# A change to a kernel

A Trainium2 kernel in Tile. Each change is traced through the code before it is run; then its result is given, and at the end why.

## The inputs

From the reference program:

~~~python
D_MODEL = 2048
BATCH = 1
SEQ = 256
DEPTH = 1
CHUNK = 64
N_MEM = 256
LN_EPS = 1e-5
ALPHA = (2 * DEPTH) ** 0.25
BETA = (8 * DEPTH) ** -0.25
D_LRU = D_MODEL
LRU_HEADS = 16
LRU_HEAD_DIM = D_LRU // LRU_HEADS
CONV_WIDTH = 4
LRU_C = 8.0
D_RWKV = D_MODEL
RWKV_HEAD_DIM = 64
RWKV_HEADS = D_RWKV // RWKV_HEAD_DIM
D_DECAY_LORA = 96
D_AAA_LORA = 96
D_GATE_LORA = 256
GN_EPS = 64e-5
D_RWKV_IN = 3 * D_RWKV + D_DECAY_LORA + D_AAA_LORA + D_GATE_LORA
N_IN = 2 * D_LRU + D_RWKV_IN + 2 * D_MODEL
XATTN_HEADS = 4
XATTN_HEAD_DIM = D_MODEL // XATTN_HEADS
D_FF = -(-(8 * D_MODEL) // (3 * 256)) * 256
kernel_name = 'hybrid_rglru_rwkv7_deepnorm_encoder'
_first_inputs = setup_inputs
~~~

The reference program's inputs, by name, type and shape:

~~~text
x: float32 [1, 256, 2048]
mem: float32 [1, 256, 2048]
ln_in_g: float32 [2048]
ln_in_b: float32 [2048]
w_in: float32 [1, 2048, 14784]
conv_w: float32 [1, 4, 2048]
conv_b: float32 [1, 2048]
lru_wa: float32 [1, 16, 128, 128]
lru_ba: float32 [1, 16, 128]
lru_wx: float32 [1, 16, 128, 128]
lru_bx: float32 [1, 16, 128]
lru_lambda: float32 [1, 2048]
rw_mu: float32 [1, 6592]
rw_w0: float32 [1, 2048]
rw_wB: float32 [1, 96, 2048]
rw_a0: float32 [1, 2048]
rw_aB: float32 [1, 96, 2048]
rw_gB: float32 [1, 256, 2048]
rw_kk: float32 [1, 2048]
rw_ka: float32 [1, 2048]
rw_rk: float32 [1, 32, 64]
rw_gn_g: float32 [1, 2048]
rw_gn_b: float32 [1, 2048]
w_out: float32 [1, 2048, 2048]
ln1_g: float32 [1, 2048]
ln1_b: float32 [1, 2048]
xa_wq: float32 [1, 2048, 2048]
xa_wk: float32 [1, 2048, 2048]
xa_wv: float32 [1, 2048, 2048]
xa_wo: float32 [1, 2048, 2048]
ln2_g: float32 [1, 2048]
ln2_b: float32 [1, 2048]
ffn_wg: float32 [1, 2048, 5632]
ffn_wu: float32 [1, 2048, 5632]
ffn_wd: float32 [1, 5632, 2048]
ln3_g: float32 [1, 2048]
ln3_b: float32 [1, 2048]
~~~

## The kernel

This version passes the check below.

~~~python
import math
from contextlib import ExitStack, contextmanager
from functools import partial
import numpy as np
import concourse.bass as bass
import concourse.tile as tile
from concourse import mybir
from concourse._compat import with_exitstack
F32 = mybir.dt.float32
F32R = mybir.dt.float32r
AF = mybir.ActivationFunctionType
ALU = mybir.AluOpType
AX = mybir.AxisListType
PSUM = bass.MemoryType.PSUM
P = 128
T = 256
D = 2048
NK = D // P
DFF = 5632
NF = DFF // P
NMEM = 256
XH = 4
XD = D // XH
NT = 16
NG = 4
DR = (7, 10)
PACE = (20, 28, 28, 16)
NB0, NB1 = 3, 5
XP, CP = 4, 5
ALPHA = float(2.0 ** 0.25)
LN_EPS = 1e-5
GN_EPS = 64e-5
CDEC = math.exp(-0.5)
_VEC = ["conv0", "conv1", "conv2", "conv3", "conv_b", "ba", "bx", "lam", "mu_r", "mu_k", "mu_v",
        "k_k", "k_a", "r_k", "gn_g", "gn_b", "g0", "b0", "g1", "b1", "g2", "b2"]
VO = {n: 16 * i for i, n in enumerate(_VEC)}
VO["mu_l"] = 16 * len(_VEC)
NV = VO["mu_l"] + 4
@with_exitstack
def trunk(ctx, tc, x, memT, vec, rows, consts, lruw, loraw, w_in, w_out, wq, wk, wv, wo, wgu, wd, out,
          dbg=None):
    nc = tc.nc
    dbg = dbg or {}
    def dump(name, t):
        if name in dbg:
            nc.gpsimd.dma_start(dbg[name], t)
    tc.cur_priority = 1000000
    units = [0]
    @contextmanager
    def stream(late=0):
        keep = tc.cur_priority
        tc.cur_priority = 64 * units[0] + late
        try:
            yield
        finally:
            tc.cur_priority = keep
    @contextmanager
    def ahead():
        keep = tc.cur_priority
        tc.cur_priority = 0
        try:
            yield
        finally:
            tc.cur_priority = keep
    waiting = []
    def defer(n, fn):
        waiting.append([n, fn])
    def passed(ins):
        for w in waiting:
            w[0] -= 1
        due = [w for w in waiting if w[0] <= 0]
        waiting[:] = [w for w in waiting if w[0] > 0]
        for w in due:
            with tc.issue_after(ins):
                w[1]()
    def flush():
        while waiting:
            waiting.pop(0)[1]()
    base = ctx.enter_context(tc.tile_pool(name="base", bufs=1))
    raws = ctx.enter_context(tc.tile_pool(name="raws", bufs=4))
    splits = ctx.enter_context(tc.tile_pool(name="splits", bufs=3))
    accs = [None]
    joins = [None]
    joins[0] = ctx.enter_context(tc.tile_pool(name="joins", bufs=2))
    dram = ctx.enter_context(tc.tile_pool(name="dram", bufs=1, space=bass.MemoryType.DRAM))
    vt = base.tile([P, NV], F32, name="vt")
    ct = base.tile([P, 768], F32, name="ct")
    ident = ct[:, 0:128]
    ones_blk = ct[:, 128:256]
    cmask = ct[:, 256:512]
    gmask = ct[:, 512:768].rearrange("p (o n) -> p o n", o=1)
    smask = ones_blk
    def col(name, i):
        return vt[:, VO[name] + i: VO[name] + i + 1]
    nlam = base.tile([P, 16], F32, name="nlam")
    epsl = base.tile([P, 2], F32, name="epsl")
    nc.vector.memset(epsl[:, 0:1], LN_EPS)
    nc.vector.memset(epsl[:, 1:2], GN_EPS)
    omu = base.tile([P, 52], F32, name="omu")
    oka = base.tile([P, 16], F32, name="oka")
    sp8 = base.tile([P, 16], F32, name="sp8")
    nsp8 = base.tile([P, 16], F32, name="nsp8")
    def softplus_consts(sp):
        lam = vt[:, VO["lam"]:VO["lam"] + 16]
        e = sp.tile([P, 16], F32, name="sp_e")
        z = sp.tile([P, 16], F32, name="sp_z")
        z2 = sp.tile([P, 16], F32, name="sp_z2")
        acc = sp.tile([P, 16], F32, name="sp_acc")
        nc.vector.tensor_scalar(nlam, lam, -1.0, None, ALU.mult)
        nc.vector.tensor_tensor(e, lam, nlam, ALU.max)
        nc.scalar.activation(e, e, AF.Exp, scale=-1.0)
        nc.vector.tensor_scalar(z, e, 2.0, None, ALU.add)
        nc.vector.reciprocal(z2, z)
        nc.vector.tensor_tensor(z, e, z2, ALU.mult)
        nc.vector.tensor_tensor(z2, z, z, ALU.mult)
        nc.vector.tensor_scalar(acc, z2, 1.0 / 19.0, 1.0 / 17.0, ALU.mult, ALU.add)
        for n in (15, 13, 11, 9, 7, 5, 3, 1):
            nc.vector.tensor_tensor(acc, acc, z2, ALU.mult)
            nc.vector.tensor_scalar(acc, acc, 1.0 / n, None, ALU.add)
        nc.vector.tensor_tensor(acc, acc, z, ALU.mult)
        nc.vector.tensor_scalar(acc, acc, 16.0, None, ALU.mult)
        nc.vector.tensor_scalar(z, nlam, 0.0, 8.0, ALU.max, ALU.mult)
        nc.vector.tensor_tensor(sp8, acc, z, ALU.add)
        nc.vector.tensor_scalar(nsp8, sp8, -1.0, None, ALU.mult)
    def split_half(src, hf):
        units[0] += 1
        with stream():
            raw = raws.tile([P, 1024], F32, name="raw")
            nc.sync.dma_start(raw, src[:, hf * 1024:(hf + 1) * 1024])
        with stream(16):
            h = splits.tile([P, 1024], F32R, name="wh")
            nc.scalar.copy(h, raw)
            l = splits.tile([P, 1024], F32R, name="wl")
            nc.vector.tensor_tensor(l, raw, h.bitcast(F32), ALU.subtract)
        return h, l
    both, keep = {}, []
    def wstat(src, xh, xl, acc):
        for hf in range(2):
            h, l = split_half(src, hf)
            for kk in range(8):
                k = hf * 8 + kk
                w = h[:, kk * P:(kk + 1) * P]
                nc.tensor.matmul(acc, w, both[id(xh[k])], start=(k == 0), stop=False)
            for kk in range(8):
                k = hf * 8 + kk
                mm = nc.tensor.matmul(acc[:, 0:T], l[:, kk * P:(kk + 1) * P], xh[k], start=False,
                                      stop=(k == 15))
            passed(mm.ins)
    def new_acc():
        return accs[0].tile([P, 512], F32, name="acc")
    def wtile(src, xh, xl, out=None):
        a = new_acc()
        wstat(src, xh, xl, a)
        with stream(32):
            t = joins[0].tile([P, T], F32, name="jl")
            nc.scalar.copy(t, a[:, T:2 * T])
            if out is None:
                out = joins[0].tile([P, T], F32, name="js")
            nc.vector.tensor_tensor(out, a[:, 0:T], t, ALU.add)
        return out
    def xstat(srcs, xh, xl):
        pt = [new_acc(), new_acc()]
        n = len(srcs)
        for u, src in enumerate(srcs):
            for hf in range(2):
                h, l = split_half(src, hf)
                first = u == 0 and hf == 0
                last = u == n - 1 and hf == 1
                for tt in range(2):
                    ts = slice(tt * P, (tt + 1) * P)
                    for kk in range(2):
                        k = u * 4 + hf * 2 + kk
                        w = h[:, kk * 512:(kk + 1) * 512]
                        nc.tensor.matmul(pt[tt], xh[k][:, ts], w, start=(first and kk == 0), stop=False)
                        nc.tensor.matmul(pt[tt], xl[k][:, ts], w, start=False, stop=False)
                    for kk in range(2):
                        k = u * 4 + hf * 2 + kk
                        nc.tensor.matmul(pt[tt], xh[k][:, ts], l[:, kk * 512:(kk + 1) * 512],
                                         start=False, stop=(last and kk == 1))
        return pt
    def split_to(src, h, l):
        nc.scalar.copy(h, src)
        nc.vector.tensor_tensor(l, src, h.bitcast(F32), ALU.subtract)
    def pair(pool, name, tag):
        t = pool.tile([P, 2 * T], F32R, name=name, tag=tag)
        h = t[:, 0:T]
        both[id(h)] = t
        keep.append(h)
        return h, t[:, T:2 * T]
    def pair_tiles(pool, n, tag):
        ps = [pair(pool, f"{tag}{k}", f"{tag}{k}") for k in range(n)]
        return [h for h, _ in ps], [l for _, l in ps]
    def ln_stats(st, pre, tt, nb):
        nc.vector.bn_stats(st[:, tt, nb, :], pre[:, tt, nb * 512:(nb + 1) * 512])
    def ln_rstd(small, st, tt):
        mv = small.tile([P, 2], F32, name="mv", tag=f"mv{tt}")
        nc.vector.bn_aggr(mv, st[:, tt])
        rs = small.tile([P, 1], F32, name="rs", tag=f"rs{tt}")
        nc.scalar.activation(rs, mv[:, 1:2], AF.Sqrt, bias=epsl[:, 0:1])
        nc.vector.reciprocal(rs, rs)
        nm = small.tile([P, 1], F32, name="nm", tag=f"nm{tt}")
        nc.vector.tensor_scalar(nm, mv[:, 0:1], rs, -1.0, ALU.mult, ALU.mult)
        return mv, rs, nm
    def load_sqrt(small):
        w = small.tile([P, 1], F32, name="warm")
        return nc.scalar.activation(w, epsl[:, 0:1], AF.Sqrt)
    def layer_norm(pre, st, gname, bname, psum, xh, xl, small, tags):
        mom = [ln_rstd(small, st, tt) for tt in range(2)]
        for nb in range(4):
            for tt in range(2):
                mv, rs, nm = mom[tt]
                s = pre[:, tt, nb * 512:(nb + 1) * 512]
                if tt == 0:
                    nc.vector.tensor_scalar(s, s, mv[:, 0:1], rs, ALU.subtract, ALU.mult)
                else:
                    nc.scalar.activation(s, s, AF.Identity, scale=rs, bias=nm)
            for k in range(4 * nb, 4 * nb + 4):
                pt = psum.tile([P, 512], F32, name="lnt", tag="mix")
                for tt in range(2):
                    nc.tensor.transpose(pt[:, tt * P:(tt + 1) * P], pre[:, tt, k * P:(k + 1) * P], ident)
                full = small.tile([P, T], F32, name="lnfull", tag=tags[k % len(tags)])
                if k % 4 == 1:
                    nc.scalar.activation(full, pt[:, 0:T], AF.Identity, scale=col(gname, k), bias=col(bname, k))
                else:
                    nc.vector.tensor_scalar(full, pt[:, 0:T], col(gname, k), col(bname, k), ALU.mult, ALU.add)
                nc.scalar.copy(xh[k], full)
                eng = nc.gpsimd if k % 4 == 3 else nc.vector
                eng.tensor_tensor(xl[k], full, xh[k].bitcast(F32), ALU.subtract)
    def affine_rows(pre, gi, name):
        with tc.tile_pool(name=name, bufs=2) as pool:
            for nb in range(8):
                s = slice(nb * 256, (nb + 1) * 256)
                gb = pool.tile([P, 2, 256], F32, name="gb")
                for n in range(2):
                    nc.scalar.dma_start(gb[:, n, :], rows[gi + n:gi + n + 1, s].broadcast_to([P, 256]))
                for tt in range(2):
                    nc.vector.tensor_tensor(pre[:, tt, s], pre[:, tt, s], gb[:, 0, :], ALU.mult)
                    nc.vector.tensor_tensor(pre[:, tt, s], pre[:, tt, s], gb[:, 1, :], ALU.add)
    h0_d = dram.tile([P, 2, 2048], F32, name="h0_d")
    xTh, xTl = pair_tiles(base, NK, "xT")
    ya_d = [dram.tile([P, T], F32, name=f"ya_d{k}") for k in range(NT)]
    k_d = [dram.tile([P, T], F32, name=f"k_d{k}") for k in range(NB1)]
    y_d = [dram.tile([P, T], F32, name=f"y_d{k}") for k in range(NT)]
    at = ExitStack()
    with ExitStack() as mx:
        rp = mx.enter_context(tc.tile_pool(name="recps", bufs=3, space=PSUM))
        mp = mx.enter_context(tc.tile_pool(name="mixps", bufs=3, space=PSUM))
        accs[0] = mx.enter_context(tc.tile_pool(name="accs", bufs=2, space=PSUM))
        wk1 = mx.enter_context(tc.tile_pool(name="wk1", bufs=1, side="right"))
        bx = ExitStack()
        boot = bx.enter_context(tc.tile_pool(name="boot", bufs=1))
        def mps():
            return mp.tile([P, 512], F32, name="mix", tag="mix")
        def rps():
            return rp.tile([P, 512], F32, name="rec", tag="rec")
        xt = boot.tile([P, 2, 2048], F32, name="xt")
        st = wk1.tile([P, 2, 4, 6], F32, name="st")
        with ahead():
            mraw = []
            for hf in range(2):
                tc.cur_priority = 65 + hf
                m = boot.tile([P, 8, T], F32, name=f"mraw{hf}")
                for q in range(2):
                    nc.sync.dma_start(m[:, 4 * q:4 * q + 4], memT[:, 8 * hf + 4 * q:8 * hf + 4 * q + 4, :])
                mraw.append(m)
        tc.cur_priority = 64 * XP + 1
        for tt in range(2):
            for hf in range(2):
                cs = slice(hf * 1024, (hf + 1) * 1024)
                nc.sync.dma_start(xt[:, tt, cs], x[tt * P:(tt + 1) * P, cs])
        tc.cur_priority = 64 * CP + 2
        nc.sync.dma_start(vt, vec)
        nc.sync.dma_start(ct, consts)
        tc.cur_priority = 1001000
        mTh, mTl = pair_tiles(boot, NK, "m")
        for k in range(NK):
            src = mraw[k // 8][:, k % 8, :]
            nc.scalar.copy(mTh[k], src)
            eng = nc.gpsimd if k % 4 == 3 else nc.vector
            eng.tensor_tensor(mTl[k], src, mTh[k].bitcast(F32), ALU.subtract)
        def early_key(k):
            kr = boot.tile([P, T], F32, name="kr", bufs=2)
            wtile(wk[k], mTh, mTl, out=kr)
            nc.sync.dma_start(k_d[k], kr)
        for k in range(NB0):
            early_key(k)
        for tt in range(2):
            for nb in range(4):
                ln_stats(st, xt, tt, nb)
        layer_norm(xt, st, "g0", "b0", mp, xTh, xTl, wk1, ("A", "B", "kkn", "kf"))
        for nb in range(4):
            s = slice(nb * 512, (nb + 1) * 512)
            nc.scalar.dma_start(h0_d[:, :, s], xt[:, :, s])
        for k in range(NB0, NB1):
            early_key(k)
        nc.vector.tensor_scalar(omu[:, 0:48], vt[:, VO["mu_r"]:VO["mu_r"] + 48], -1.0, 1.0, ALU.mult, ALU.add)
        nc.vector.tensor_scalar(omu[:, 48:52], vt[:, VO["mu_l"]:VO["mu_l"] + 4], -1.0, 1.0, ALU.mult, ALU.add)
        nc.vector.tensor_scalar(oka, vt[:, VO["k_a"]:VO["k_a"] + 16], -1.0, 1.0, ALU.mult, ALU.add)
        softplus_consts(wk1)
        bx.close()
        gx = ExitStack()
        grp = gx.enter_context(tc.tile_pool(name="grp", bufs=1, reuse_waits="tile"))
        rhsz = [grp.tile([P, 512], F32, name=f"rhsz{j}") for j in range(2)]
        for b in rhsz:
            nc.gpsimd.memset(b, 0.0)
        x1z = grp.tile([P, 2, 16, 32], F32, name="x1z")
        nc.gpsimd.memset(x1z, 0.0)
        zz = grp.tile([P, 2, 16, 32], F32, name="zz")
        nc.gpsimd.memset(zz, 0.0)
        ymat = grp.tile([P, 16, 64], F32, name="ymat")
        nc.gpsimd.memset(ymat, 0.0)
        dtg = grp.tile([P, 4, 4, 65], F32, name="dtg")
        nc.gpsimd.memset(dtg[:, :, :, 0:1], 1.0)
        def shifted(acc, mu_c, omu_c, out_t):
            with stream(32):
                nc.scalar.activation(out_t, acc, AF.Copy, scale=omu_c)
                nc.vector.scalar_tensor_tensor(out_t[:, 1:T], acc[:, 0:T - 1], mu_c, out_t[:, 1:T],
                                               ALU.mult, ALU.add)
        lo = [grp.tile([P, T], F32, name=f"lo{j}") for j in range(4)]
        for j in range(4):
            a = wtile(w_in[j], xTh, xTl)
            shifted(a, vt[:, VO["mu_l"] + j:VO["mu_l"] + j + 1], omu[:, 48 + j:49 + j], lo[j])
            if j == 0:
                nc.scalar.activation(lo[j], lo[j], AF.Tanh)
            if j < 2:
                nc.gpsimd.memset(lo[j][96:97, :], 1.0)
            else:
                nc.scalar.activation(lo[j], lo[j], AF.Sigmoid)
        def decay_rates(g, jp, rates):
            if jp == 0:
                rates.append(grp.tile([P, 4, T], F32, name="avg"))
                rates.append(grp.tile([P, 4, T], F32, name="evg"))
            avg, evg = rates
            lw = wk1.tile([P, 2, 2, P], F32, name="lw")
            nc.gpsimd.dma_start(lw, loraw[2 * g + jp, :, 0:2])
            for n, dst in ((0, evg), (1, avg)):
                ps = mps()
                for jj in range(2):
                    nc.tensor.matmul(ps[:, jj * T:(jj + 1) * T], lw[:, n, jj, :], lo[n], start=True, stop=True)
                nc.scalar.activation(dst[:, 2 * jp:2 * jp + 2], ps.rearrange("p (j t) -> p j t", j=2), AF.Sigmoid)
            for j in range(2 * jp, 2 * jp + 2):
                nc.vector.tensor_tensor_scan(evg[:, j], cmask, evg[:, j], 0.0, ALU.mult, ALU.add)
        def decay_exps(avg, evg):
            dm = grp.tile([P, 4, 4], F32, name="dm", bufs=2)
            ev4 = evg.rearrange("p j (c t) -> p j c t", c=4)
            for j in range(4):
                nc.scalar.activation(dtg[:, j, :, 1:65], ev4[:, j], AF.Exp, scale=-CDEC)
            nc.vector.tensor_copy(dm, dtg[:, :, :, 64])
            nc.scalar.activation(evg, evg, AF.Exp, scale=CDEC)
            return avg, evg, dm
        def rwkv_group(g, pace, avg, evg, dm):
            kkr = grp.tile([P, 4, 4, P], F32, name="kkr")
            gt = grp.tile([P, 4, 2, 4, P], F32, name="gt")
            bkt = grp.tile([P, 4, 4, P], F32, name="bkt")
            sv = grp.tile([P, 4, 512], F32, name="sv")
            yb = wk1.tile([P, 4, T], F32, name="yb", bufs=2)
            scr = dram.tile([2, 2, 16, 32, 32], F32, name="scr", bufs=2)
            scx = dram.tile([2, 2, 16, 16, 2, 32], F32, name="scx", bufs=2)
            nc.gpsimd.memset(sv[64:128, 0::2, :], 0.0)
            nc.gpsimd.memset(sv[0:64, 1::2, :], 0.0)
            for j in range(4):
                i = 4 * g + j
                u = 4 + 3 * i
                fs = slice(j * P, (j + 1) * P)
                tile_stage(g, j, i, u, fs, avg[:, j], evg[:, j], dtg[:, j], kkr[:, j], bkt, sv, yb, gt)
            def chain():
                recurrence(g, kkr, gt, bkt, sv, dm, yb, scr, scx, pace)
            defer(3, chain)
            return yb
        def halves(tl):
            b = tl.rearrange("p c n -> p (c n)").rearrange("p (a n) -> p a n", a=2)
            return b[:, :, 0:64], b[:, :, 192:256], b[:, :, 64:192]
        def parity(tl):
            v = tl.rearrange("p (c t) -> p c t", c=4)
            return v[:, 0::2], v[:, 1::2]
        def tile_stage(g, j, i, u, fs, av, ev, dt, kr, bkt, sv, yb, gt):
            z = {}
            q = {}
            def key_direction():
                zk = z["k"]
                sq = wk1.tile([P, T], F32, name="sq", tag="A")
                nc.scalar.activation(sq, zk, AF.Square, scale=col("k_k", i))
                ps = mps()
                nc.tensor.matmul(ps[:, 0:T], ones_blk, sq, start=True, stop=True)
                nrm = wk1.tile([P, T], F32, name="nrm", tag="B")
                nc.scalar.activation(nrm, ps[:, 0:T], AF.Sqrt)
                nc.vector.tensor_scalar(nrm, nrm, 1e-12, None, ALU.max)
                nc.vector.reciprocal(nrm, nrm)
                kkn = wk1.tile([P, T], F32, name="kkn")
                nc.vector.scalar_tensor_tensor(kkn, zk, col("k_k", i), nrm, ALU.mult, ALU.mult)
                nc.vector.tensor_tensor(halves(kr)[2].rearrange("p a (b t) -> p a b t", b=2),
                                        kkn.rearrange("p (a b t) -> p a b t", a=2, b=2),
                                        dt[:, :, 0:64].rearrange("p (a b) t -> p a b t", a=2), ALU.mult)
                bk = wk1.tile([P, 4, P], F32, name="bk", bufs=2)
                ae = wk1.tile([P, T], F32, name="ae", tag="B")
                nc.vector.tensor_tensor(ae, av, ev, ALU.mult)
                ba, bb, bc = halves(bk)
                nc.vector.tensor_tensor(bc, kkn.rearrange("p (a n) -> p a n", a=2),
                                        ae.rearrange("p (a n) -> p a n", a=2), ALU.mult)
                kf = wk1.tile([P, T], F32, name="kf")
                nc.vector.tensor_scalar(kf, av, col("k_a", i), oka[:, i:i + 1], ALU.mult, ALU.add)
                nc.vector.tensor_tensor(kf, kf, zk, ALU.mult)
                k0, k1 = parity(kf)
                e0, e1 = parity(ev)
                nc.vector.tensor_tensor(ba, k0, e0, ALU.mult)
                nc.vector.tensor_tensor(bb, k1, e1, ALU.mult)
                q["bk"], q["kf"] = bk, kf
            def receptance():
                ra, rb, _ = halves(kr)
                r0, r1 = parity(z["r"])
                nc.vector.tensor_tensor(ra, r0, dt[:, 0::2, 1:65], ALU.mult)
                nc.vector.tensor_tensor(rb, r1, dt[:, 1::2, 1:65], ALU.mult)
                q["rkf"] = wk1.tile([P, T], F32, name="rkf", tag="A")
                nc.vector.scalar_tensor_tensor(q["rkf"], z["r"], col("r_k", i), q["kf"], ALU.mult, ALU.mult)
            def values():
                ps = mps()
                for a in range(2):
                    nc.tensor.transpose(ps[:, a * P:(a + 1) * P], z["v"][:, a * P:(a + 1) * P], ident)
                psv = ps[:, 0:T].rearrange("p (a n) -> p a n", a=2)
                nc.scalar.copy(sv[0:64, 0::2, fs], psv[0:64])
                nc.scalar.copy(sv[64:128, 1::2, fs], psv[64:128])
                ps = mps()
                nc.tensor.matmul(ps[:, 0:T], ones_blk, q["rkf"], start=True, stop=True)
                nc.vector.tensor_tensor(yb[:, j, :], ps[:, 0:T], z["v"], ALU.mult)
            def key_rows():
                ps = mps()
                for c in range(4):
                    nc.tensor.transpose(ps[:, c * P:(c + 1) * P], q["bk"][:, c, :], ident)
                nc.scalar.copy(bkt[:, j], ps.rearrange("p (c n) -> p c n", c=4))
            def products():
                pt = [mps(), mps()]
                for c in range(4):
                    for hh in range(2):
                        rows = slice(64 * hh, 64 * hh + 64)
                        nc.tensor.matmul(pt[hh][:, c * P:(c + 1) * P], q["bk"][rows, c, :], kr[rows, c, :],
                                         start=True, stop=True)
                for hh in range(2):
                    ps = pt[hh]
                    nc.vector.tensor_tensor(gt[:, j, hh].rearrange("p (a b) n -> p a (b n)", a=2),
                                            ps.rearrange("p (a n) -> p a n", a=2),
                                            gmask.broadcast_to([P, 2, 256]), ALU.mult)
            for nm, n in (("k", 1), ("r", 0), ("v", 2)):
                a = wtile(w_in[u + n], xTh, xTl)
                z[nm] = wk1.tile([P, T], F32, name=f"z{nm}", bufs=2)
                shifted(a, col("mu_" + nm, i), omu[:, 16 * n + i:16 * n + i + 1], z[nm])
                if nm == "k":
                    defer(2, key_direction)
                elif nm == "r":
                    defer(1, receptance)
            defer(1, values)
            defer(2, key_rows)
            defer(3 if j == 3 else 4, products)
        def recurrence(g, kkr, gt, bkt, sv, dm, yb, scr, scx, pace):
            gi = gt.rearrange("p i h c n -> p (i h) c n")
            for pr in range(2):
                q = 64 * (1 - pr)
                for b in range(2):
                    r0 = q + 32 * b
                    with ahead():
                      nc.sync.dma_start(
                        scr[b, pr].rearrange("(i a) s t -> s i a t", a=2),
                        gi[r0:r0 + 32, :, pr::2, r0:r0 + 32])
            al = grp.tile([P, 32, 32], F32, name="al", tag="t4")
            for jh in range(2):
                with ahead():
                  nc.sync.dma_start(al[64 * jh:64 * jh + 64],
                                    scr.rearrange("b p i s t -> (b p i) s t"))
            xi = grp.tile([P, 16, 32], F32, name="xi", tag="t2a")
            pd = grp.tile([P, 16, 32], F32, name="pd", tag="t2b")
            nc.vector.memset(al.rearrange("p s t -> p (s t)")[:, 0:1024:33], -1.0)
            nc.vector.memset(xi, 0.0)
            xf = xi.rearrange("p j t -> p (j t)")
            nc.vector.memset(xf[0:64, 0:512:34], 1.0)
            nc.vector.memset(xf[64:128, 1:512:34], 1.0)
            for t in range(1, 32):
                nj = t // 2 + 1
                nc.vector.tensor_tensor(pd[:, 0:nj, 0:t + 1], xi[:, 0:nj, 0:t + 1],
                                        al[:, 0:t + 1, t].rearrange("p (o s) -> p o s", o=1)
                                        .broadcast_to([P, nj, t + 1]), ALU.mult)
                nc.vector.tensor_reduce(xi[:, 0:nj, t], pd[:, 0:nj, 0:t + 1], AX.X, ALU.add, negate=True)
            with ahead():
                for jh in range(2):
                    nc.sync.dma_start(scx[:, :, :, :, jh, :].rearrange("b p i j t -> (b p i) j t"),
                                      xi[64 * jh:64 * jh + 64])
                for b in range(2):
                    for pr in range(2):
                        r0 = 64 * (1 - pr) + 32 * b
                        nc.sync.dma_start(ymat[r0:r0 + 32, :, 32 * b:32 * b + 32],
                                          scx[b, pr].rearrange("i j h t -> (j h) i t"))
            defer(pace, partial(chunk_steps, g, kkr, gt, bkt, sv, dm, yb, gi))
        def chunk_steps(g, kkr, gt, bkt, sv, dm, yb, gi):
            for pr in range(2):
                q = 64 * (1 - pr)
                nc.vector.transpose(x1z[q:q + 32, pr], ymat[q:q + 32, :, 0:32])
            psz = rps()
            for pr in range(2):
                q = 64 * (1 - pr)
                for it in range(16):
                    lhsT = gi[:, it // 2, (it % 2) * 2 + pr, q + 32:q + 64]
                    nc.tensor.matmul(psz[q + 32:q + 64, it * 32:(it + 1) * 32], lhsT, x1z[:, pr, it, :],
                                     start=True, stop=True, skip_group_check=True)
            for pr in range(2):
                q = 64 * (1 - pr)
                nc.scalar.copy(zz[q + 32:q + 64, pr].rearrange("p i t -> p (i t)"), psz[q + 32:q + 64, :])
            psy = rps()
            for pr in range(2):
                q = 64 * (1 - pr)
                for it in range(16):
                    nc.tensor.matmul(psy[q:q + 32, it * 32:(it + 1) * 32], zz[:, pr, it, :], ymat[:, it, 32:64],
                                     start=True, stop=True, skip_group_check=True)
            for pr in range(2):
                q = 64 * (1 - pr)
                nc.vector.tensor_scalar(ymat[q:q + 32, :, 32:64],
                                        psy[q:q + 32, :].rearrange("p (i t) -> p i t", i=16), -1.0, None, ALU.mult)
            dump(f"ymat{g}", ymat)
            smat = grp.tile([P, 512], F32, name="smat", tag="t2a")
            ott = grp.tile([P, 2, 512], F32, name="ott", tag="t4")
            ot = [ott[:, a] for a in range(2)]
            for c in range(4):
                pp = c % 2
                p0, q0 = 64 * pp, 64 * (1 - pp)
                pso = rps()
                first = True
                if c > 0:
                    for j in range(4):
                        nc.tensor.matmul(pso[:, j * P:(j + 1) * P], kkr[:, j, c, :], smat[:, j * P:(j + 1) * P],
                                         start=first, stop=False, skip_group_check=True)
                        first = False
                for h in range(8):
                    hs = slice(h * 64, (h + 1) * 64)
                    nc.tensor.matmul(pso[q0:q0 + 64, hs], gi[:, h, c, q0:q0 + 64], sv[:, c, hs],
                                     start=(c == 0 and h == 0), stop=False, skip_group_check=True)
                rz = rhsz[pp]
                nc.scalar.copy(rz[q0:q0 + 64, :], pso[q0:q0 + 64, :])
                pss = rps()
                for h in range(8):
                    hs = slice(h * 64, (h + 1) * 64)
                    nc.tensor.matmul(pss[q0:q0 + 64, hs], ymat[:, h * 2 + c // 2, :], rz[:, hs],
                                     start=True, stop=True, skip_group_check=True)
                nc.vector.tensor_scalar(sv[q0:q0 + 64, c, :], pss[q0:q0 + 64, :], -1.0, None, ALU.mult)
                if c < 3:
                    dms = grp.tile([P, 512], F32, name="dms")
                    for j in range(4):
                        nc.gpsimd.tensor_scalar(dms[:, j * P:(j + 1) * P], smask, dm[:, j, c:c + 1], None, ALU.mult)
                    psn = rps()
                    for j in range(4):
                        nc.tensor.matmul(psn[:, j * P:(j + 1) * P], bkt[:, j, c, :], sv[:, c, j * P:(j + 1) * P],
                                         start=True, stop=True, skip_group_check=True)
                    if c == 0:
                        nc.vector.tensor_tensor(smat, psn, dms, ALU.mult)
                    else:
                        nc.vector.tensor_tensor(smat, psn, smat, ALU.add)
                        nc.vector.tensor_tensor(smat, smat, dms, ALU.mult)
                for h in range(8):
                    hs = slice(h * 64, (h + 1) * 64)
                    nc.tensor.matmul(pso[p0:p0 + 64, hs], gi[:, h, c, p0:p0 + 64], sv[:, c, hs],
                                     start=(c == 0 and h == 0), stop=(h == 7), skip_group_check=True)
                nc.scalar.copy(ot[c // 2][p0:p0 + 64, :], pso[p0:p0 + 64, :])
            for a in range(2):
                o3 = ot[a].rearrange("p (h v) -> p h v", h=8)
                sm = wk1.tile([P, 8], F32, name="gsm")
                nc.vector.tensor_reduce(sm, o3, AX.X, ALU.add)
                nc.vector.tensor_scalar(sm, sm, 1.0 / 64.0, None, ALU.mult)
                nc.vector.tensor_tensor(o3, o3, sm.rearrange("p (h o) -> p h o", o=1).broadcast_to([P, 8, 64]),
                                        ALU.subtract)
                sqo = grp.tile([P, 512], F32, name="sqo", tag="t2b")
                nc.scalar.activation(sqo, ot[a], AF.Square)
                vr = wk1.tile([P, 8], F32, name="gvr")
                nc.vector.tensor_reduce(vr, sqo.rearrange("p (h v) -> p h v", h=8), AX.X, ALU.add)
                nc.scalar.activation(vr, vr, AF.Sqrt, scale=1.0 / 64.0, bias=epsl[:, 1:2])
                rv = wk1.tile([P, 8], F32, name="grv")
                nc.vector.reciprocal(rv, vr)
                nc.vector.tensor_tensor(o3, o3, rv.rearrange("p (h o) -> p h o", o=1).broadcast_to([P, 8, 64]),
                                        ALU.mult)
            for j in range(4):
                i = 4 * g + j
                fs = slice(j * P, (j + 1) * P)
                lw = wk1.tile([P, 2, P], F32, name="lwg", bufs=2)
                nc.gpsimd.dma_start(lw, loraw[i // 2, :, 2:4, i % 2])
                ps = rps()
                for a in range(2):
                    last = nc.tensor.transpose(ps[:, a * P:(a + 1) * P], ot[a][:, fs], ident)
                on = wk1.tile([P, T], F32, name="on", tag="A")
                nc.scalar.activation(on, ps[:, 0:T], AF.Identity, scale=col("gn_g", i), bias=col("gn_b", i))
                nc.vector.tensor_tensor(on, on, yb[:, j, :], ALU.add)
                ps = rps()
                with tc.issue_after(last.ins):
                    for a in range(2):
                        nc.tensor.matmul(ps[:, 0:T], lw[:, a, :], lo[2 + a], start=(a == 0), stop=(a == 1))
                nc.vector.tensor_tensor(yb[:, j, :], on, ps[:, 0:T], ALU.mult)
            dump(f"yb{g}", yb)
        evac = [None]
        def lru_pair(i0, late=None):
            st = []
            def recurrent_gates(i, uc, lrw):
                ps = mps()
                for n in range(2):
                    nc.tensor.matmul(ps[:, n * T:(n + 1) * T], lrw[:, n, :], uc, start=True, stop=True)
                rr = wk1.tile([P, T], F32, name="rr", bufs=2)
                nc.scalar.activation(rr, ps[:, 0:T], AF.Sigmoid, bias=col("ba", i))
                ii = wk1.tile([P, T], F32, name="ii", bufs=2)
                nc.scalar.activation(ii, ps[:, T:2 * T], AF.Sigmoid, bias=col("bx", i))
                nc.vector.tensor_tensor(ii, ii, uc, ALU.mult)
                th = wk1.tile([P, T], F32, name="th", bufs=2)
                nc.scalar.activation(th, rr, AF.Tanh, scale=sp8[:, i:i + 1])
                st.append((i, rr, ii, th))
            for i in (i0, i0 + 1):
                lrw = wk1.tile([P, 2, P], F32, name="lrw", bufs=2)
                nc.gpsimd.dma_start(lrw, lruw[:, i])
                ua = wk1.tile([P, T], F32, name="ur", tag="ge", bufs=2)
                wtile(w_in[52 + 3 * i], xTh, xTl, out=ua)
                uc = wk1.tile([P, T], F32, name="uc", bufs=2)
                with stream(32):
                    evac[0] = nc.scalar.activation(uc, ua, AF.Identity, scale=col("conv3", i),
                                                   bias=col("conv_b", i))
                    for s in (1, 2, 3):
                        nc.vector.scalar_tensor_tensor(uc[:, s:T], ua[:, 0:T - s], col(f"conv{3 - s}", i),
                                                       uc[:, s:T], ALU.mult, ALU.add)
                defer(4, partial(recurrent_gates, i, uc, lrw))
            gates = []
            for i in (i0, i0 + 1):
                ga = wtile(w_in[53 + 3 * i], xTh, xTl)
                ge = wk1.tile([P, T], F32, name="ge", bufs=2)
                with stream(32):
                    nc.scalar.activation(ge, ga, AF.Square, scale=math.sqrt(0.044715))
                    nc.vector.scalar_tensor_tensor(ge, ge, 1.0, ga, ALU.add, ALU.mult)
                    nc.scalar.activation(ge, ge, AF.Sigmoid, scale=2.0 * math.sqrt(2.0 / math.pi))
                    nc.vector.tensor_tensor(ge, ge, ga, ALU.mult)
                gg = wtile(w_in[54 + 3 * i], xTh, xTl)
                sa = wk1.tile([P, T], F32, name="sa", bufs=2)
                with stream(32):
                    last = nc.scalar.activation(sa, gg, AF.Sigmoid)
                nc.vector.tensor_tensor(sa, sa, ge, ALU.mult)
                gates.append(sa)
            with tc.issue_after(last.ins):
                for i, rr, ii, th in st:
                    nc.scalar.activation(rr, rr, AF.Exp, scale=nsp8[:, i:i + 1])
                if late is not None:
                    late()
            for i, rr, ii, th in st:
                a2 = wk1.tile([P, T], F32, name="a2", tag="sb", bufs=2)
                nc.scalar.activation(a2, rr, AF.Square)
                nc.vector.scalar_tensor_tensor(th, a2, 1.0, th, ALU.add, ALU.mult)
            def scans():
                with tc.issue_after(evac[0].ins):
                    for i, rr, ii, th in st:
                        nc.scalar.activation(th, th, AF.Sqrt)
                for (i, rr, ii, th), sa in zip(st, gates):
                    nc.vector.tensor_tensor(ii, ii, th, ALU.mult)
                    nc.vector.tensor_tensor_scan(th, rr, ii, 0.0, ALU.mult, ALU.add)
                    nc.vector.tensor_tensor(sa, th, sa, ALU.mult)
                    nc.sync.dma_start(ya_d[i], sa)
                    dump(f"ya{i}", sa)
            defer(5, scans)
        def gate_group(g, yb):
            for j in range(4):
                i = 4 * g + j
                gb = wtile(w_in[100 + i], xTh, xTl)
                sb = wk1.tile([P, T], F32, name="sb", bufs=2)
                with stream(32):
                    nc.scalar.activation(sb, gb, AF.Sigmoid)
                nc.vector.tensor_tensor(sb, sb, yb[:, j, :], ALU.mult)
                yr = wk1.tile([P, T], F32, name="yar", bufs=2)
                with ahead():
                    nc.gpsimd.dma_start(yr, ya_d[i])
                nc.vector.tensor_tensor(yr, sb, yr, ALU.add)
                if g < NG - 1:
                    with ahead():
                        nc.sync.dma_start(y_d[i], yr)
                else:
                    split_to(yr, yh[i], yl[i])
                dump(f"y{i}", yr)
        prev = None
        rates = []
        for jp in range(2):
            decay_rates(0, jp, rates)
        for g in range(NG):
            yb = rwkv_group(g, PACE[g], *(rates if g else decay_exps(*rates)))
            if prev is not None:
                gate_group(g - 1, prev)
            if g < NG - 1:
                rates, full = [], []
                defer(DR[0], partial(decay_rates, g + 1, 0, rates))
                defer(DR[1], partial(decay_rates, g + 1, 1, rates))
                lru_pair(4 * g)
                lru_pair(4 * g + 2, late=lambda: full.append(decay_exps(*rates)))
                rates = full[0]
            prev = yb
        lru_pair(NT - 4)
        gx.close()
        mid = ctx.enter_context(tc.tile_pool(name="mid", bufs=1, reuse_waits="tile"))
        hres = mid.tile([P, 2, 2048], F32, name="hres")
        ap1 = at.enter_context(tc.tile_pool(name="attn1", bufs=1, reuse_waits="tile"))
        yh, yl = pair_tiles(ap1, NK, "A")
        yload = []
        for k in range(NT - 4):
            yr = ap1.tile([P, T], F32, name="yr", tag=f"B{k}")
            nc.gpsimd.dma_start(yr, y_d[k])
            yload.append(yr)
        lru_pair(NT - 2)
        flush()
        for k in range(NT - 4):
            split_to(yload[k], yh[k], yl[k])
        gate_group(NG - 1, prev)
    mp = ctx.enter_context(tc.tile_pool(name="mps2", bufs=4, reuse_waits="tile", space=PSUM))
    accs[0] = ctx.enter_context(tc.tile_pool(name="accs2", bufs=4, reuse_waits="tile", space=PSUM))
    def residual(nb, pt, st):
        for tt in range(2):
            s = hres[:, tt, nb * 512:(nb + 1) * 512]
            nc.vector.scalar_tensor_tensor(s, s, ALPHA, pt[tt], ALU.mult, ALU.add)
            ln_stats(st, hres, tt, nb)
    with at:
        ap_ = at.enter_context(tc.tile_pool(name="attn", bufs=1, reuse_waits="tile"))
        sm_ = at.enter_context(tc.tile_pool(name="attns", bufs=1, reuse_waits="tile"))
        for nb in range(4):
            s = slice(nb * 512, (nb + 1) * 512)
            nc.gpsimd.dma_start(hres[:, :, s], h0_d[:, :, s])
        affine_rows(hres, 0, "gb0")
        dump("h0", hres)
        st = ap_.tile([P, 2, 4, 6], F32, name="st1")
        for nb in range(4):
            pt = xstat([w_out[nb, u] for u in range(4)], yh, yl)
            residual(nb, pt, st)
        dump("pre1", hres)
        layer_norm(hres, st, "g1", "b1", mp, xTh, xTl, sm_, ("f0", "f1", "f2"))
        mTh, mTl = pair_tiles(ap1, NK, "B")
        for k in range(2):
            mraw = ap_.tile([P, 8, T], F32, name="mraw", tag=f"vh{k}")
            nc.scalar.dma_start(mraw, memT[:, 8 * k:8 * k + 8, :])
            for kk in range(8):
                split_to(mraw[:, kk, :], mTh[8 * k + kk], mTl[8 * k + kk])
        kTh, kTl = pair_tiles(ap1, NK, "A")
        for k in range(NB1):
            kr = ap1.tile([P, T], F32, name="kr", tag=f"Kr{k % 2}")
            nc.scalar.dma_start(kr, k_d[k])
            split_to(kr, kTh[k], kTl[k])
        for k in range(NB1, NK):
            a = wtile(wk[k], mTh, mTl)
            split_to(a, kTh[k], kTl[k])
        vh = [ap_.tile([P, 2048], F32R, name=f"vh{m}", tag=f"vh{m}") for m in range(2)]
        vl = [ap_.tile([P, 2048], F32R, name=f"vl{m}") for m in range(2)]
        for nb in range(4):
            pt = xstat([wv[nb, u] for u in range(4)], mTh, mTl)
            for m in range(2):
                split_to(pt[m], vh[m][:, nb * 512:(nb + 1) * 512], vl[m][:, nb * 512:(nb + 1) * 512])
        oTh, oTl = [None] * NK, [None] * NK
        sc = float(XD) ** -0.5
        for hd in range(XH):
            b0 = 4 * (hd % 2)
            qs = [pair(ap1, "q", f"B{b0 + k}") for k in range(4)]
            qh, ql = [h for h, _ in qs], [l for _, l in qs]
            for k in range(4):
                a = wtile(wq[hd * 4 + k], xTh, xTl)
                split_to(a, qh[k], ql[k])
            pp = [pair(ap1, "pT", f"B{8 + b0 // 2 + m}") for m in range(2)]
            pTh, pTl = [h for h, _ in pp], [l for _, l in pp]
            pn = []
            for tt in range(2):
                ts = slice(tt * P, (tt + 1) * P)
                ps = mp.tile([P, 512], F32, name="mix", tag="mix")
                s = ps[:, 0:NMEM]
                for k in range(4):
                    kk = hd * 4 + k
                    nc.tensor.matmul(s, qh[k][:, ts], kTh[kk], start=(k == 0), stop=False)
                    nc.tensor.matmul(s, qh[k][:, ts], kTl[kk], start=False, stop=False)
                    nc.tensor.matmul(s, ql[k][:, ts], kTh[kk], start=False, stop=(k == 3))
                mxx = sm_.tile([P, 1], F32, name="mxx")
                nc.vector.tensor_reduce(mxx, s, AX.X, ALU.max)
                pe = ap1.tile([P, NMEM], F32, name="pe", tag=f"B{12 + b0 // 2 + tt}")
                nc.vector.tensor_scalar(pe, s, mxx, None, ALU.subtract)
                sme = sm_.tile([P, 1], F32, name="sme")
                last = nc.scalar.activation(pe, pe, AF.Exp, scale=sc, accum_out=sme)
                rse = sm_.tile([P, 1], F32, name="rse")
                nc.vector.reciprocal(rse, sme)
                nc.vector.tensor_scalar(pe, pe, rse, None, ALU.mult)
                pn.append(pe)
            for m in range(2):
                ps = mp.tile([P, 512], F32, name="mix", tag="mix")
                for tt in range(2):
                    nc.tensor.transpose(ps[:, tt * P:(tt + 1) * P], pn[tt][:, m * P:(m + 1) * P], ident)
                split_to(ps[:, 0:T], pTh[m], pTl[m])
            for k in range(4):
                kk = hd * 4 + k
                cs = slice(kk * P, (kk + 1) * P)
                ps = mp.tile([P, 512], F32, name="mix", tag="mix")
                o = ps[:, 0:T]
                for m in range(2):
                    nc.tensor.matmul(o, vh[m][:, cs], pTh[m], start=(m == 0), stop=False)
                    nc.tensor.matmul(o, vh[m][:, cs], pTl[m], start=False, stop=False)
                    nc.tensor.matmul(o, vl[m][:, cs], pTh[m], start=False, stop=(m == 1))
                oTh[kk], oTl[kk] = pair(ap1, "oT", f"A{kk}")
                split_to(o, oTh[kk], oTl[kk])
            if hd == 0:
                affine_rows(hres, 2, "gb1")
        dump("h1", hres)
        with tc.issue_after(last.ins):
            load_sqrt(sm_)
        st = ap_.tile([P, 2, 4, 6], F32, name="st2")
        for nb in range(4):
            pt = xstat([wo[nb, u] for u in range(4)], oTh, oTl)
            residual(nb, pt, st)
        dump("pre2", hres)
        layer_norm(hres, st, "g2", "b2", mp, xTh, xTl, sm_, ("f0", "f1", "f2"))
    with ExitStack() as fx:
        fp = fx.enter_context(tc.tile_pool(name="ffn", bufs=1, reuse_waits="tile"))
        fs_ = fx.enter_context(tc.tile_pool(name="ffs", bufs=2, reuse_waits="tile"))
        fh, fl = pair_tiles(fp, NF, "f")
        for f in range(NF):
            ag = wtile(wgu[2 * f], xTh, xTl)
            sg = fs_.tile([P, T], F32, name="fsg")
            last = nc.scalar.activation(sg, ag, AF.Silu)
            au = wtile(wgu[2 * f + 1], xTh, xTl)
            nc.vector.tensor_tensor(sg, sg, au, ALU.mult)
            split_to(sg, fh[f], fl[f])
            if f == 1:
                affine_rows(hres, 4, "gb2")
                dump("h2", hres)
        with tc.issue_after(last.ins):
            load_sqrt(fs_)
        gb = fp.tile([P, 2, 2048], F32, name="gb3")
        for n in range(2):
            nc.scalar.dma_start(gb[:, n, :], rows[6 + n:7 + n, :].broadcast_to([P, 2048]))
        st = fs_.tile([P, 2, 4, 6], F32, name="st3")
        for nb in range(4):
            pt = xstat([wd[nb, u] for u in range(11)], fh, fl)
            residual(nb, pt, st)
        mom = [ln_rstd(fs_, st, tt) for tt in range(2)]
        for tt, nb in ((0, 0), (0, 3), (1, 3), (0, 1), (1, 0), (0, 2), (1, 1), (1, 2)):
            mv, rs, nm = mom[tt]
            s = slice(nb * 512, (nb + 1) * 512)
            hs = hres[:, tt, s]
            if nb == 3:
                nc.scalar.activation(hs, hs, AF.Identity, scale=rs, bias=nm)
                nc.gpsimd.tensor_tensor(hs, hs, gb[:, 0, s], ALU.mult)
                nc.gpsimd.tensor_tensor(hs, hs, gb[:, 1, s], ALU.add)
            else:
                nc.vector.scalar_tensor_tensor(hs, hs, mv[:, 0:1], gb[:, 0, s], ALU.subtract, ALU.mult)
                nc.vector.scalar_tensor_tensor(hs, hs, rs, gb[:, 1, s], ALU.mult, ALU.add)
            nc.sync.dma_start(out[tt * P:(tt + 1) * P, s], hs)
def _pack_w(w):
    k, n = w.shape
    return np.ascontiguousarray(w.reshape(k // P, P, n // P, P).transpose(2, 1, 0, 3)).reshape(n // P, P, k)
def _pack_x(w):
    k, n = w.shape
    return np.ascontiguousarray(
        w.reshape(k // 512, 4, P, n // 512, 512).transpose(3, 0, 2, 1, 4)).reshape(n // 512, k // 512, P, 2048)
def _consts():
    c = np.zeros((P, 768), np.float32)
    c[:, 0:128] = np.eye(P)
    hb = np.arange(P) // 64
    blk = (hb[:, None] == hb[None, :]).astype(np.float32)
    c[:, 128:256] = blk
    m = np.ones(T, np.float32)
    m[::64] = 0.0
    c[:, 256:512] = m[None, :]
    s = np.arange(64)
    strict = (s[:, None] < s[None, :]).astype(np.float32)
    incl = (s[:, None] <= s[None, :]).astype(np.float32)
    even = np.concatenate([np.tile(incl, (2, 1)), np.tile(strict, (2, 1))], axis=1)
    odd = np.concatenate([np.tile(strict, (2, 1)), np.tile(incl, (2, 1))], axis=1)
    c[:, 512:768] = np.concatenate([even, odd], axis=1)
    return c
def _layout(i):
    a = {k: np.asarray(v) for k, v in i.items()}
    o = {}
    o["x"] = a["x"][0]
    o["memT"] = np.ascontiguousarray(a["mem"][0].T.reshape(NK, P, T).transpose(1, 0, 2))
    mu = a["rw_mu"][0]
    def pad(v, n):
        return np.concatenate([v, np.zeros(n - v.shape[0], v.dtype)])
    v = {"conv0": a["conv_w"][0, 0], "conv1": a["conv_w"][0, 1], "conv2": a["conv_w"][0, 2],
         "conv3": a["conv_w"][0, 3], "conv_b": a["conv_b"][0], "ba": a["lru_ba"][0], "bx": a["lru_bx"][0],
         "lam": a["lru_lambda"][0], "mu_r": mu[0:2048], "mu_k": mu[2048:4096], "mu_v": mu[4096:6144],
         "k_k": a["rw_kk"][0], "k_a": a["rw_ka"][0],
         "r_k": a["rw_rk"][0], "gn_g": a["rw_gn_g"][0], "gn_b": a["rw_gn_b"][0],
         "g0": a["ln_in_g"], "b0": a["ln_in_b"], "g1": a["ln1_g"][0], "b1": a["ln1_b"][0],
         "g2": a["ln2_g"][0], "b2": a["ln2_b"][0]}
    cols = [v[n].reshape(16, P).T for n in _VEC]
    ml = np.concatenate([pad(mu[6144:6240], P), pad(mu[6240:6336], P), mu[6336:6592]])
    cols.append(ml.reshape(4, P).T)
    o["vec"] = np.ascontiguousarray(np.concatenate(cols, axis=1))
    o["rows"] = np.stack([a["ln_in_g"], a["ln_in_b"], a["ln1_g"][0], a["ln1_b"][0],
                          a["ln2_g"][0], a["ln2_b"][0], a["ln3_g"][0], a["ln3_b"][0]])
    o["consts"] = _consts()
    o["lruw"] = np.ascontiguousarray(
        np.stack([a["lru_wa"][0], a["lru_wx"][0]], axis=1).transpose(2, 0, 1, 3))
    wB = np.concatenate([a["rw_wB"][0], a["rw_w0"], np.zeros((31, D), np.float32)])
    aB = np.concatenate([a["rw_aB"][0], a["rw_a0"], np.zeros((31, D), np.float32)])
    gB = a["rw_gB"][0]
    lw = np.stack([wB, aB, gB[0:P], gB[P:2 * P]], axis=1)
    o["loraw"] = np.ascontiguousarray(lw.reshape(P, 4, NT // 2, 2, P).transpose(2, 0, 1, 3, 4))
    w = a["w_in"][0]
    b = 4096
    zc = np.zeros((D, 32), np.float32)
    parts = [w[:, b + 6144:b + 6240], zc, w[:, b + 6240:b + 6336], zc, w[:, b + 6336:b + 6592]]
    for t in range(NT):
        for s in (b, b + 2048, b + 4096):
            parts.append(w[:, s + t * P:s + (t + 1) * P])
    ga = b + 6592
    for t in range(NT):
        for s in (0, 2048, ga):
            parts.append(w[:, s + t * P:s + (t + 1) * P])
    parts.append(w[:, ga + 2048:ga + 4096])
    o["w_in"] = _pack_w(np.concatenate(parts, axis=1))
    o["w_out"] = _pack_x(a["w_out"][0])
    o["wq"] = _pack_w(a["xa_wq"][0])
    o["wk"] = _pack_w(a["xa_wk"][0])
    o["wv"] = _pack_x(a["xa_wv"][0])
    o["wo"] = _pack_x(a["xa_wo"][0])
    gu = np.stack([a["ffn_wg"][0].reshape(D, NF, P), a["ffn_wu"][0].reshape(D, NF, P)], axis=2)
    o["wgu"] = _pack_w(gu.reshape(D, 2 * DFF))
    o["wd"] = _pack_x(a["ffn_wd"][0])
    return o
_NAMES = ["x", "memT", "vec", "rows", "consts", "lruw", "loraw", "w_in", "w_out", "wq", "wk", "wv", "wo",
          "wgu", "wd"]
def kernel(**inputs):
    import concourse.bacc as bacc
    from concourse.bass_utils import run_bass_kernel_spmd
    o = _layout(inputs)
    nc = bacc.Bacc("TRN2", target_bir_lowering=False, num_devices=1)
    arrays, args = {}, []
    for n in _NAMES:
        a = np.ascontiguousarray(o[n])
        arrays[f"in_{n}_dram"] = a
        args.append(nc.dram_tensor(f"in_{n}_dram", a.shape, mybir.dt.from_np(a.dtype), kind="ExternalInput").ap())
    args.append(nc.dram_tensor("out_0_dram", (T, D), F32, kind="ExternalOutput").ap())
    with tile.TileContext(nc) as tc:
        trunk(tc, *args)
    r = run_bass_kernel_spmd(nc, [arrays], core_ids=[0])
    return r.results[0]["out_0_dram"].reshape(1, T, D)
~~~

## The check

Each version is built for the chip and then run in the instruction-level simulator with its race detector on. The run must end, and the outputs must be finite and agree with the reference within bounds. A version can fail by a data race, a semaphore race, a deadlock, NaN or inf, wrong values, a read of memory that it has not written, or a refusal by the build. The simulator fills memory that was never written with NaN and refuses most reads of bytes that still belong to an earlier tile. Tile gives a tile its slot at its first write; tiles of one tag take their slots in the order in which the code first writes them, while other ready work may be reordered; a deadlock over slots is found when the kernel is built.

## Change 1, to the kernel above

~~~diff
--- before.py
+++ after.py
@@ -24,7 +24,7 @@
 NT = 16
 NG = 4
 DR = (7, 10)
-PACE = (20, 28, 28, 16)
+PACE = (20, 28, 20, 20)
 NB0, NB1 = 3, 5
 XP, CP = 4, 5
 ALPHA = float(2.0 ** 0.25)
@@ -226,6 +226,11 @@
                 nc.scalar.copy(xh[k], full)
                 eng = nc.gpsimd if k % 4 == 3 else nc.vector
                 eng.tensor_tensor(xl[k], full, xh[k].bitcast(F32), ALU.subtract)
+    def affine_block(pre, g, b, nb):
+        s = slice(nb * 512, (nb + 1) * 512)
+        for tt in range(2):
+            nc.vector.tensor_tensor(pre[:, tt, s], pre[:, tt, s], g[:, s], ALU.mult)
+            nc.vector.tensor_tensor(pre[:, tt, s], pre[:, tt, s], b[:, s], ALU.add)
     def affine_rows(pre, gi, name):
         with tc.tile_pool(name=name, bufs=2) as pool:
             for nb in range(8):
@@ -676,14 +681,20 @@
             decay_rates(0, jp, rates)
         for g in range(NG):
             yb = rwkv_group(g, PACE[g], *(rates if g else decay_exps(*rates)))
+            if g == NG - 1:
+                lru_pair(NT - 6)
             if prev is not None:
                 gate_group(g - 1, prev)
             if g < NG - 1:
                 rates, full = [], []
                 defer(DR[0], partial(decay_rates, g + 1, 0, rates))
                 defer(DR[1], partial(decay_rates, g + 1, 1, rates))
-                lru_pair(4 * g)
-                lru_pair(4 * g + 2, late=lambda: full.append(decay_exps(*rates)))
+                exps = lambda: full.append(decay_exps(*rates))
+                if g < NG - 2:
+                    lru_pair(4 * g)
+                    lru_pair(4 * g + 2, late=exps)
+                else:
+                    lru_pair(4 * g, late=exps)
                 rates = full[0]
             prev = yb
         lru_pair(NT - 4)
@@ -715,11 +726,15 @@
         for nb in range(4):
             s = slice(nb * 512, (nb + 1) * 512)
             nc.gpsimd.dma_start(hres[:, :, s], h0_d[:, :, s])
-        affine_rows(hres, 0, "gb0")
-        dump("h0", hres)
+        gb0 = []
+        for n in range(2):
+            b = ap_.tile([P, 2048], F32, name="gb0", tag=f"vh{n}")
+            nc.gpsimd.dma_start(b, rows[n:n + 1, :].broadcast_to([P, 2048]))
+            gb0.append(b)
         st = ap_.tile([P, 2, 4, 6], F32, name="st1")
         for nb in range(4):
             pt = xstat([w_out[nb, u] for u in range(4)], yh, yl)
+            affine_block(hres, gb0[0], gb0[1], nb)
             residual(nb, pt, st)
         dump("pre1", hres)
         layer_norm(hres, st, "g1", "b1", mp, xTh, xTl, sm_, ("f0", "f1", "f2"))
~~~

### Trace

1. The diff, hunk by hunk.
   - `PACE` changes: entry 2 goes 28 to 20, entry 3 goes 16 to 20. This moves the trace points of `chunk_steps(2)` and `chunk_steps(3)`.
   - `affine_block` is new: in-place vector multiply and add on `pre[:, tt, s]`, with 512 columns per block.
   - Group loop: `lru_pair(10)` moves from g=2 to g=3, after `rwkv_group(3)` and before `gate_group(2)`. At g=2 `late=exps` goes to `lru_pair(8)`.
   - Attention: `affine_rows(hres, 0, "gb0")` becomes two [P, 2048] tiles of `ap_`, tags `vh0` and `vh1`, applied block by block before `residual`.

2. Clock for the deferred work. In `wstat`, `passed(mm.ins)` stands inside the `hf` loop, so a `wtile` is 2 passes. A group is 12 wtiles, 24 passes; an `lru_pair` is 12; a `gate_group` is 8. Counting from the start of group 0, the unchanged part runs as follows.
   - g=0: group 0–24, chain at 27, `chunk_steps(0)` at 47, lru 24–48.
   - g=1: group 48–72, chain at 75, `chunk_steps(1)` at 103, gate 72–80, lru 80–104.
   - g=2: group 104–128, chain at 131, gate 128–136, `lru_pair(8)` 136–148.
   - New g=3: group 148–172, chain at 175, `lru_pair(10)` 172–184, `gate_group(2)` 184–192, `lru_pair(12)` 192–204, then `gx.close()`.
   - `chunk_steps(2)` falls at 131+20 = 151 and `chunk_steps(3)` at 175+20 = 195.

3. Are `rates` ready when `exps` runs? `DR = (7, 10)` is armed at 136, so `decay_rates` fires at 143 and 146. `late()` is called after the sixth wtile, at 148. Both entries are in `rates` and both halves are filled. The lambda looks `rates` up when called, still in the same iteration, and `rates = full[0]` follows. Closed by 10 < 12.

4. Are the single buffers of the rates free? `avg(3)` and `evg(3)` are first written at 143. The last readers of `avg(2)` and `evg(2)` are in `key_direction` for j=3, at 126. The last use of `dtg` by group 2 is `receptance`, at 127; its overwrite at 148 comes later in the trace and on the same tile. `dm` has two slots: `dm(3)` takes that of `dm(1)`, last read by `chunk_steps(1)` at 103. Closed.

5. `chunk_steps(2)` at 151 now falls inside group 3, which begins at 148; before, it came at 159, one pass before 160. Which single-slot tiles of `grp` does group 3 write before 151?
   - `kkr(3)`: `key_direction` of j=0 is armed at 150 with 2, so 152.
   - `bkt(3)`: `key_rows`, armed at 154 with 2, so 156.
   - `gt(3)`: `products`, armed at 154 with 4, so 158.
   - `sv(3)`: `nc.gpsimd.memset(sv[64:128, 0::2, :], 0.0)` is issued at the top of `rwkv_group`, at 148. This precedes the reads and writes of `sv(2)` at 151.

6. Is that a slot cycle? The first write of `sv(3)` must wait for the release of `sv(2)`, which depends on all its accessors, those in `chunk_steps(2)` included. So it is deadlock only if `chunk_steps(2)` needs something behind that memset.
   - Its inputs, among them `kkr(2)`, `gi` of group 2, `bkt(2)`, `dm(2)`, `sv(2)`, `yb(2)`, `ymat`, `x1z` and `zz`, all come from the trace up to 131 or from its own body.
   - Its PSUM comes from `rps()`; the group-3 stages use `mps()`, another pool.
   - Its `on` tiles have tag "A", bufs 1. The preceding "A" tile is `rkf` of (2, j=3), read by `values` at 129. The next is `sq` at 152, behind it.
   - `smat`, `ott` and `sqo` follow `xi`, `al` and `pd` of recurrence 2 on their tags, as before.
   - `issue_after` ties its TensorE work to the matmul of pass 151, in the r tile. That needs `accs`, `splits`, `joins` and `zk`, and none of these needs `sv(3)`.
   
   The first consumer of `sv(3)` is `values` at 155, whose `nc.scalar.copy(sv[0:64, 0::2, fs], psv[0:64])` may hold a "mix" bank while waiting; `chunk_steps` takes no "mix" bank.

7. Could the memset block the Pool queue ahead of `nc.gpsimd.tensor_scalar(dms...)` or the `lwg` loads? An instruction without its slot is not yet placed, and other ready work may go before it; the order within a tag concerns only first writes of `sv`. No cycle appears. The cost is a stall, not corruption, since the release covers the late accessors.

8. The second new order: `gate_group(2)` reads `ya_d[10]` and `ya_d[11]`, now produced by the pair just before it. `defer(5, scans)` is armed at 184 and due at 189. In `gate_group(2)`, j=0 takes 185–186 and reads `ya_d[8]`; j=1 takes 187–188 and reads `ya_d[9]`; j=2 takes 189–190, and its `nc.gpsimd.dma_start(yr, ya_d[i])` is traced after the wtile. The store `nc.sync.dma_start(ya_d[i], sa)` for both 10 and 11 is therefore traced at 189, before either read. The Trainium skill's DMA page orders two DMAs only by the first one's completion semaphore; `ya_d` are DRAM tiles, so the read-after-write edge gets that wait. `ahead()` changes priority, not the edge. `ya_d[8]` and `ya_d[9]` come from the scans at 153. Closed with one pass to spare.

9. Two-slot tiles around the moved pair. `scans(8)` runs at 153; the next `rr`/`th` writes come at 172+6 = 178. `scans(10)` runs at 189; the next `th` comes at 198. `a2` shares tag "sb" with the gate tiles and is consumed at 184, before the first `sb`. `yb(3)` reuses the slot of `yb(1)`, last read by `gate_group(1)` by 136. `recurrence(3)` at 175 rewrites `ymat` after `chunk_steps(2)` at 151. Indices 8, 10, 12 and 14 each run once.

10. Does `chunk_steps(3)` end before `gx.close()`? It is traced at 195, the close at 204. Its `yb` is read by `gate_group(3)`, after `flush()`.

11. The gb0 tiles. Each is 2048 x 4 = 8192 bytes per partition; the other users of `vh0`/`vh1` are `mraw` (8 x 256 x 4 = 8192) and `vh` (8192). No tag grows, and the 4 KiB temporary pool disappears. `mraw` is first written after `affine_block` nb=3 in trace order, so the slots pass gb0, mraw, vh. The source `rows[n:n+1, :].broadcast_to([P, 2048])` is a repeated read of an fp32 DRAM row with an fp32 destination, legal from the Pool queue.

12. Values. `h0_d` holds the normalised input; rows 0 and 1 are `ln_in_g` and `ln_in_b`. For nb=0 the block is columns 0–511, for nb=2 1024–1535, for nb=3 1536–2047, with `hres` and gb sliced alike. `affine_block` precedes `residual` on the same block, and `xstat` does not read `hres`. Every element gets the same multiply and add once before `ALPHA`. The vector operands all start at partition 0, so the Vector page's two-input quadrant hang does not apply.

13. Weighing. The riskiest new access is the memset of `sv(3)` traced three passes before `chunk_steps(2)` uses `sv(2)`; it closes because the release waits on all accessors and `defer(pace, partial(chunk_steps, ...))` pulls in nothing that stands behind `sv(3)`. Next is `ya_d[10]`, closed by `defer(5, scans)` at 189 against a read after 190. A slot deadlock is the leading remaining risk; the forecast is a pass.

Verdict before the run: it passes the check (chance of passing: 80 in 100).

### Result

The version passed the check. It also gave the right result on a Trainium2 chip.

## Why change 1 passed

A near version produced NaN or inf:

~~~text
NonfiniteError: ya_d10_106 has 32768 nan elements, 100%
~~~

From that version to this one:

~~~diff
--- before.py
+++ after.py
@@ -682,4 +682,6 @@
         for g in range(NG):
             yb = rwkv_group(g, PACE[g], *(rates if g else decay_exps(*rates)))
+            if g == NG - 1:
+                lru_pair(NT - 6)
             if prev is not None:
                 gate_group(g - 1, prev)
@@ -696,5 +698,4 @@
                 rates = full[0]
             prev = yb
-        lru_pair(NT - 6)
         lru_pair(NT - 4)
         gx.close()
~~~

The order most easily broken is `ya_d[10]` and `ya_d[11]`: `gate_group(2)` loads them with `nc.gpsimd.dma_start(yr, ya_d[i])`, and their only writer is the deferred `nc.sync.dma_start(ya_d[i], sa)` of `lru_pair(10)`. Tile draws dependences in the order the code traces accesses, so the store must be traced first.

`lru_pair(NT - 6)` before `gate_group(g - 1, prev)` keeps this. The pair ends at pass 184, `defer(5, scans)` fires at 189, and the load for j=2 is traced after that wtile's second pass, 190. The load then waits for the store.

In the near version the pair stood after the loop. There `gate_group(2)` takes passes 172–180 and loads `ya_d[10]` after 178. The pair takes 180–192 and its scans come at 197. No earlier write exists for the load to wait on, so it reads filler: `ya_d10_106 has 32768 nan elements, 100%`, which is 128 x 256, the whole tile. The message names the tile; the load as its reader is inferred from the code.

The deciding rule rests on the code's order and Tile's dependence tracking; the NaN filler is the check's. The other tight place, the memset of `sv(3)` traced at 148 before `chunk_steps(2)` at 151, holds because a tile's release depends on all its accessors, later-traced ones included.

The trace in hindsight. Step 8 decided it: store at 189 against a load after 190, the very order that the near version breaks. Recounted, the clock of step 2 holds (24, 12 and 8 passes; `chunk_steps(2)` at 151, `chunk_steps(3)` at 195), as do 143, 146 and 148 in step 3, 126 and 127 in step 4, and 178 and 198 in step 9. 

Steps 6 and 7 leaned in part on how the scheduler holds back a memset without its slot. The result settles that doubt: the build found no slot cycle over `sv`, and the chip run was right. The stall of step 7 is not measured by any run shown. Step 13 ranked `sv` above `ya_d[10]`; both were closed.

To carry over. When a producer whose store is deferred by a pass count is moved against its consumer, count passes to confirm that the store is traced before the first load of that DRAM tile; Tile gives no wait for a write traced later.
